# A change to a kernel

A Trainium2 kernel in Tile for eight cores. Each change is traced through the code before it is run; then its result is given, and at the end why.

## The inputs

From the reference program:

~~~python
D_MODEL = 1024
BATCH = 1
SEQ = 1024
DEPTH = 1
CHUNK = 64
EPS = 1e-6
RWKV_HEAD = 64
RWKV_HEADS = 8
RWKV_WIDTH = RWKV_HEADS * RWKV_HEAD
DECAY_LORA = 64
ICLR_LORA = 64
GATE_LORA = 128
GN_EPS = 64e-5
MLSTM_HEADS = 4
MLSTM_DK = 64
MLSTM_DV = 128
MLSTM_QK = MLSTM_HEADS * MLSTM_DK
MLSTM_WIDTH = MLSTM_HEADS * MLSTM_DV
CONV_WIDTH = 4
GATE_SOFTCAP = 15.0
MIX_WIDTH = RWKV_WIDTH + MLSTM_WIDTH
RWKV_COLS = 3 * RWKV_WIDTH + DECAY_LORA + ICLR_LORA + GATE_LORA
MLSTM_COLS = 2 * MLSTM_QK + 2 * MLSTM_WIDTH + 2 * MLSTM_HEADS
IN_COLS = RWKV_COLS + MLSTM_COLS
N_GROUPS = 4
EXPERTS_PER_GROUP = 8
N_EXPERTS = N_GROUPS * EXPERTS_PER_GROUP
TOP_K = 2
D_EXPERT = 256
kernel_name = 'hybrid_rwkv7_mlstm_hmoe_block'
~~~

The reference program's inputs, by name, type and shape, before any split over the cores:

~~~text
x: bfloat16 [1, 1024, 1024]
c: bfloat16 [1, 1024]
ada_w: bfloat16 [1, 1024, 6144]
ada_b: bfloat16 [1, 6144]
mix_norm_w: bfloat16 [1, 1024]
w_in: bfloat16 [1, 1024, 3336]
rwkv_mu: bfloat16 [1, 1792]
rwkv_w0: bfloat16 [1, 512]
rwkv_w_up: bfloat16 [1, 64, 512]
rwkv_a0: bfloat16 [1, 512]
rwkv_a_up: bfloat16 [1, 64, 512]
rwkv_g_up: bfloat16 [1, 128, 512]
rwkv_k_k: bfloat16 [1, 512]
rwkv_k_a: bfloat16 [1, 512]
rwkv_r_k: bfloat16 [1, 8, 64]
rwkv_gn_w: bfloat16 [1, 512]
rwkv_gn_b: bfloat16 [1, 512]
mlstm_conv_w: bfloat16 [1, 4, 512]
mlstm_conv_b: bfloat16 [1, 512]
mlstm_i_b: bfloat16 [1, 4]
mlstm_f_b: bfloat16 [1, 4]
mlstm_hn_w: bfloat16 [1, 512]
w_out: bfloat16 [1, 1024, 1024]
ffn_norm_w: bfloat16 [1, 1024]
moe_w_group: bfloat16 [1, 1024, 4]
moe_b_group: bfloat16 [1, 4]
moe_w_router: bfloat16 [1, 1024, 32]
moe_b_router: bfloat16 [1, 32]
moe_w_gate: bfloat16 [1, 32, 1024, 256]
moe_w_up: bfloat16 [1, 32, 1024, 256]
moe_w_down: bfloat16 [1, 32, 256, 1024]
final_norm_w: bfloat16 [1024]
~~~

## The kernel

This version passes the check below. Parts that the changes do not touch are left out, as marked.

~~~python
import concourse.bass as bass
from concourse import mybir
F32 = mybir.dt.float32
BF = mybir.dt.bfloat16
I32 = mybir.dt.uint32
FH = mybir.dt.float16
ALU = mybir.AluOpType
AF = mybir.ActivationFunctionType
AX = mybir.AxisListType
ALL = ("core_a", "core_b", "hbm")
GROUPS = [list(range(8))]
DECAY_C = 0.6065306597126334
# ... lines 13 to 39 left out
def kernel(tc, ins, outs):
# ... lines 41 to 44 left out
    V, A, G, T, SP = nc.vector, nc.scalar, nc.gpsimd, nc.tensor, nc.sync
# ... lines 46 to 49 left out
    with tc.sbuf_pool(name="const", bufs=1) as cp, tc.sbuf_pool(name="mid", bufs=1) as mp, \
            tc.psum_pool(name="ps", bufs=7) as pp, \
            tc.psum_pool(name="pf", bufs=1) as pfp, \
            tc.tile_pool(name="dram", bufs=1, space=bass.MemoryType.DRAM) as dp:
        def ps(dt=F32, n=512):
            return pp.tile([128, n], dt, name="psb", tag="psb")
        pfill = pfp.tile([128, 512], F32, name="pfill", tag="pfill")
        def fill(n):
            for _ in range(n):
                T.matmul(pfill[:], lhsT=onesb[:], rhs=rmask[:], start=True, stop=True)
# ... lines 60 to 69 left out
        A.activation(out=warm[:, 1:2], in_=warm[:, 0:1], func=AF.Tanh)
# ... lines 71 to 79 left out
        A.dma_start(out=xt[:], in_=ins["x"][0, bass.ds(pid * 128, 128), :])
        for i, n in enumerate(("mix_norm_w", "ffn_norm_w")):
            A.dma_start(out=prA[8 * i:8 + 8 * i, :], in_=rows(ins[n][0]))
        A.dma_start(out=prA[16:22, :], in_=rows(ins["ada_b"][0]))
# ... lines 84 to 93 left out
        for i, n in enumerate(("rwkv_w0", "rwkv_a0", "rwkv_k_k", "rwkv_k_a")):
            SP.dma_start(out=prow[3 + i:4 + i, 0:64], in_=ins[n][0].unsqueeze(0))
        SP.dma_start(out=prow[7:8, 0:64], in_=ins["rwkv_r_k"][0])
        for i, n in enumerate(("rwkv_gn_w", "rwkv_gn_b", "mlstm_hn_w")):
            SP.dma_start(out=prow[8 + i:9 + i, 0:64], in_=ins[n][0].unsqueeze(0))
# ... lines 99 to 104 left out
        SP.dma_start(out=ifb_b[:, 0:1], in_=ins["mlstm_i_b"][0, bass.ds(hid, 1)].unsqueeze(0).to_broadcast([8, 1]))
        SP.dma_start(out=ifb_b[:, 1:2], in_=ins["mlstm_f_b"][0, bass.ds(hid, 1)].unsqueeze(0).to_broadcast([8, 1]))
# ... lines 107 to 118 left out
        G.affine_select(out=ident[:], in_=ident[:], pattern=[[-1, 128]], compare_op=ALU.not_equal,
                        fill=1.0, base=0, channel_multiplier=1)
        identb = ct([128, 128], BF, "identb")
        V.tensor_copy(out=identb[:], in_=ident[:])
# ... lines 123 to 131 left out
        G.affine_select(out=mstr[:, 0, :], in_=bdo[:], pattern=[[1, 128]], compare_op=ALU.is_gt,
                        fill=0.0, base=0, channel_multiplier=-1)
        G.affine_select(out=mstr[:, 1, :], in_=bdo[:], pattern=[[1, 128]], compare_op=ALU.is_ge,
                        fill=0.0, base=0, channel_multiplier=-1)
# ... lines 136 to 138 left out
        V.tensor_copy(out=ident16[:], in_=ident[:])
# ... lines 140 to 142 left out
        for li, b in enumerate(levs):
# ... lines 144 to 146 left out
            G.affine_select(out=v[:, :, 1, :], in_=o[:, :, 1, :], pattern=[[-2 * b, n2], [0, b]],
                            compare_op=ALU.is_ge, fill=0.0, base=0, channel_multiplier=1)
            G.affine_select(out=v[:, :, 1, :], in_=v[:, :, 1, :], pattern=[[2 * b, n2], [0, b]],
                            compare_op=ALU.is_ge, fill=0.0, base=b - 1, channel_multiplier=-1)
        cneg = ct([128, 4, 128], BF, "cneg")
        G.memset(cneg[:], 0.0)
        G.affine_select(out=cneg[:], in_=cneg[:], pattern=[[0, 4], [1, 128]], compare_op=ALU.is_ge,
                        fill=-1e30, base=0, channel_multiplier=-1)
        selb = ct([72, 8, 128], BF, "selb")
        G.memset(selb[:], 0.0)
        for i in range(3):
            G.affine_select(out=selb[32 * i:32 * i + 8], in_=selb[32 * i:32 * i + 8], pattern=[[-1, 8], [0, 128]],
                            compare_op=ALU.not_equal, fill=1.0, base=0, channel_multiplier=1)
# ... lines 160 to 162 left out
        id64 = ct([128, 64], F32, "id64")
        for q in range(2):
            V.tensor_copy(out=id64[64 * q:64 * q + 64, :], in_=ident[64 * q:64 * q + 64, 64 * q:64 * q + 64])
# ... lines 166 to 168 left out
        G.affine_select(out=utri[:], in_=onesb[:], pattern=[[1, 128]], compare_op=ALU.is_gt, fill=0.0, base=0,
                        channel_multiplier=-1)
        iot = ct([128, 128], FH, "iot")
        G.iota(out=iot[:], pattern=[[1, 128]], base=0, channel_multiplier=0, allow_small_or_imprecise_dtypes=True)
        tid = ct([128, 8], F32, "tid")
        G.iota(out=tid[:], pattern=[[128, 8]], base=0, channel_multiplier=1, allow_small_or_imprecise_dtypes=True)
        spare = ct([128, 1], F32, "spare")
        G.iota(out=spare[:], pattern=[[0, 1]], base=1024, channel_multiplier=1, allow_small_or_imprecise_dtypes=True)
# ... lines 177 to 180 left out
        def rstd_of(src, tagp, n, eps, width, mp=None):
            junk = ct([128, 1024], F32, "sqj", mp)
            ss = ct([128, 1], F32, tagp + "ss")
            A.activation(out=junk[:, 0:width], in_=src, func=AF.Square, accum_out=ss[:])
# ... lines 185 to 188 left out
        def x_T(R):
            pt = pp.tile([128, 1024], BF, name="psb", tag="psb")
# ... lines 191 to 197 left out
            else:
                A.copy(out=dst, in_=pv)
        pA = pp.tile([128, 64], BF, name="psb", tag="psb")
        T.transpose(pA[:, 0:8], prC[:], identb[0:8, 0:8])
        cc = ct([128, 8], F32, "cc")
        V.tensor_copy(out=cc[:], in_=pA[:, 0:8])
        sg = ct([128, 8], F32, "sg")
        A.activation(out=sg[:], in_=cc[:], func=AF.Tanh, scale=0.5)
        sc = ct([128, 8], F32, "sc")
        V.tensor_scalar(out=sg[:], in0=sg[:], scalar1=0.5, scalar2=0.5, op0=ALU.mult, op1=ALU.add)
        V.tensor_mul(out=sc[:], in0=sg[:], in1=cc[:])
        def split3(dst, src, tagp):
            V.tensor_copy(out=dst[:, :, 0], in_=src)
            d1 = ct([128, 8], F32, tagp + "d1")
            V.tensor_tensor(out=d1[:], in0=src, in1=dst[:, :, 0], op=ALU.subtract)
            V.tensor_copy(out=dst[:, :, 1], in_=d1[:])
            V.tensor_tensor(out=dst[:, :, 2], in0=d1[:], in1=dst[:, :, 1], op=ALU.subtract)
# ... lines 215 to 218 left out
        pA = pp.tile([128, 64], BF, name="psb", tag="psb")
        T.transpose(pA[:, 0:22], prA[:], identb[0:22, 0:22])
        pcA = ct([128, 22], F32, "pcA")
        V.tensor_copy(out=pcA[:], in_=pA[:, 0:22])
# ... lines 223 to 231 left out
        v8 = lambda c0: wrows[:, c0:c0 + 512].rearrange("p (s f) -> p s f", s=8)
        wse = wsend[:].rearrange("p (h two) f -> p h two f", two=2)
        V.tensor_copy(out=wsend[:, :, 0:64], in_=v8(0))
        V.tensor_copy(out=wsend[:, :, 64:128], in_=v8(512))
        A.copy(out=wsend[:, :, 128:192], in_=v8(1024))
        A.copy(out=wsend[:, :, 192:256], in_=v8(RW + 1024))
        h4 = lambda c0, n: wrows[:, c0:c0 + 4 * n].rearrange("p (h f) -> p h f", h=4)
# ... lines 239 to 244 left out
        A.copy(out=wse[:, :, 0, 384:512], in_=vm4)
        V.tensor_copy(out=wse[:, :, 1, 384:448], in_=vm4[:, :, 64:128])
        modm = ct([128, 7], F32, "modm")
        V.tensor_reduce(out=modm[:, 0:6], in_=pmv.rearrange("p h i c -> p i h c"), axis=AX.XY, op=ALU.add)
        V.tensor_tensor(out=modm[:, 0:6], in0=modm[:, 0:6], in1=pcA[:, 16:22], op=ALU.add)
        V.tensor_copy(out=modm[:, 6:7], in_=r1[:])
        mod = ct([128, 8, 7], F32, "mod")
        exchange(tc, mod[:], modm[:], repeat="R p f -> S p R f")
        V.tensor_copy(out=wse[:, :, 1, 448:512], in_=vm4[:, :, 0:64])
        wrecv = ct([128, 8, 514], BF, "wrecv", ap_)
        exchange(tc, wrecv[:], wsend[:], stream="b", rearrange="R p S f -> S p R f")
# ... lines 256 to 260 left out
        SP.dma_start(out=brow[:, 0:4], in_=ins["moe_b_group"][0:1, :].to_broadcast([128, 4]))
        SP.dma_start(out=brow[:, 4:36], in_=ins["moe_b_router"][0:1, :].to_broadcast([128, 32]))
        fwb = ct([128, 1024], BF, "fwb")
        SP.dma_start(out=fwb[:], in_=ins["final_norm_w"][:].unsqueeze(0).to_broadcast([128, 1024]))
# ... lines 265 to 269 left out
        V.tensor_scalar(out=dg[:, 0, :], in0=ident[:], scalar1=r1[:], scalar2=None, op0=ALU.mult)
        pt = ps()
        T.matmul(pt[:, 0:128], lhsT=ones[:], rhs=dg[:, 0, :], start=True, stop=True)
        A.copy(out=rbo[:], in_=pt[:, 0:128])
# ... lines 274 to 276 left out
        V.tensor_copy(out=modt[:].rearrange("p (r f) -> p r f", r=8), in_=mod[:, :, 0:6])
        modf = modt[:]
        aT = ct([128, 2, 8], F32, "aT")
        for i, off in ((0, 8), (1, 32)):
            V.scalar_tensor_tensor(out=aT[:, i, :], in0=modf[:, off:off + 8], scalar=1.0, in1=pcA[:, 8 * i:8 + 8 * i],
                                   op0=ALU.add, op1=ALU.mult)
        sh3 = ct([128, 8, 3], BF, "sh3")
# ... lines 284 to 300 stand in the diff
            st, sp_ = j == 0, j == 7
            T.matmul(pbB[0:3, 256:512], lhsT=sh3[:, j, :], rhs=wl[:, j, :], start=st, stop=sp_)
        pbA = ps()
        for j in range(8):
            st, sp_ = j == 0, j == 7
            T.matmul(pbA[0:3, 0:384], lhsT=sh3[:, j, :], rhs=wrecv[:, j, 0:384], start=st, stop=sp_)
        pbC = ps()
        for j in range(8):
            st, sp_ = j == 0, j == 7
            T.matmul(pbC[0:3, 0:130], lhsT=sh3[:, j, :], rhs=wrecv[:, j, 384:514], start=st, stop=sp_)
        brl = ct([3, 256], F32, "brl", ae_)
        V.tensor_copy(out=brl[:], in_=pbB[0:3, 256:512])
# ... lines 313 to 316 left out
        A.copy(out=brw[:, 0:384], in_=pbA[0:3, 0:384])
        A.copy(out=brw[:, 384:514], in_=pbC[0:3, 0:130])
        lb = ct([128, 2], F32, "lb")
        V.tensor_copy(out=lb[:], in_=pbc[:, 0:2])
        lsend = ct([128, 2, 128], F32, "lsend", ae_)
        split_w(wrecv, 0, 0, 128)
        for i in range(2):
            p_ = ps()
            for j in range(8):
                for (w_, st, sp_) in ((whi, j == 0, False), (wlo, False, j == 7)):
# ... lines 327 to 344 left out
        def proj(c0, hh):
            p_ = ps()
            for j in range(8):
                for (w_, st, sp_) in ((whi, j == 0, False), (wlo, False, j == 7)):
                    T.matmul(p_[:], lhsT=w_[:, j, c0:c0 + 128], rhs=xT[:, j, 512 * hh:512 * hh + 512], start=st, stop=sp_)
# ... lines 350 to 364 left out
        def proj_qk():
# ... lines 366 to 370 left out
            V.tensor_copy(out=qraw[:, 0:3], in_=nfb[:, 4:5].to_broadcast([128, 3]))
        def proj_vm():
            for R in range(8):
                p_ = ps()
                for j in range(8):
                    for (w_, st, sp_) in ((whi, j == 0, False), (wlo, False, j == 7)):
# ... lines 377 to 380 left out
        def misc_a():
# ... lines 382 to 384 left out
            G.dma_start(out=part[:, :].rearrange("(r p) f -> p r f", p=128), in_=zb[:].unsqueeze(1).to_broadcast([128, 9, 1024]))
# ... lines 386 to 392 left out
        def misc_b():
            mrw = ct([128, 4, 8], F32, "mrw")
            V.tensor_copy(out=mrw[:, 0, :], in_=modf[:, 16:24])
            V.tensor_copy(out=mrw[:, 1, :], in_=aT[:, 1, :])
            V.tensor_copy(out=mrw[:, 2, :], in_=modf[:, 24:32])
            V.tensor_copy(out=mrw[:, 3, :], in_=modf[:, 40:48])
            pmr = ps()
            T.transpose(pmr[0:32, 0:128], mrw[:].rearrange("p a j -> p (a j)"), ident[:])
            mrt = ct([32, 128], F32, "mrt", mp)
            A.copy(out=mrt[:], in_=pmr[0:32, 0:128])
            mdr = dp.tile([4, 1024], F32, name="mdr")
            SP.dma_start(out=mdr[:, :].rearrange("a (j p) -> (a j) p", p=128), in_=mrt[:])
            return mrw, mdr
        def late_rows():
            gm = mp.tile([128, 2, 1024], F32, name="rowgm", tag="lrecv")
            shr = mp.tile([128, 1024], F32, name="rowsh", tag="oraw")
            gfr = mp.tile([128, 1024], F32, name="rowgf", tag="qraw")
            SP.dma_start(out=gm[:], in_=mdr[0:2, :].unsqueeze(0).to_broadcast([128, 2, 1024]))
            SP.dma_start(out=shr[:], in_=mdr[2:3, :].to_broadcast([128, 1024]))
            SP.dma_start(out=gfr[:], in_=mdr[3:4, :].to_broadcast([128, 1024]))
            return gm, shr, gfr
        def router_w():
# ... lines 415 to 417 left out
            G.tensor_tensor(out=wra[:], in0=wr32[:], in1=aT[:, 1, :].unsqueeze(2).to_broadcast([128, 8, 36]), op=ALU.mult)
            return wr32, wra
        def router_rows(wr32):
            pl = ps()
            for j in range(8):
                T.matmul(pl[:, 0:36], lhsT=mrw[:, 2, j:j + 1].to_broadcast([128, 128]), rhs=wr32[:, j, :],
# ... lines 424 to 426 left out
        mx = tc.sbuf_pool(name="mix", bufs=1, reuse_waits="tile")
# ... lines 428 to 430 left out
        SHARE = {"PTe": "at", "Pe": "bt", "Qe": "kt", "Qh": "bh", "P2": "kh", "Q2": "sq", "RHS": "lw", "SA": "lg", "DT32": "qsg", "UW": "shtmpf", "qtm": "shtmpf", "rkp": "sq", "PT": "sig", "WM": "cs",
                 "X": "csp", "D": "rn", "DT": "kkn", "AT16": "eGm", "yr": "eG", "kw": "kr", "yc0": "rr", "yc1": "km"}
# ... lines 433 to 435 left out
        S_ = {}
        def shift(t, i, name):
            o = xt_([128, 512], name)
            tm = pools[-1].tile([128, 512], F32, name="shtmp", tag="shtmp", bufs=2)
            A.activation(out=tm[:], in_=t[:, 1:513], func=AF.Identity, scale=om(i), bias=fb[:, i:i + 1])
            V.scalar_tensor_tensor(out=o[:], in0=t[:, 0:512], scalar=col(i), in1=tm[:], op0=ALU.mult, op1=ALU.add)
            return o
        def shift_full(src, i, name):
            o = xt_([128, 8, 128], name)
            tmp = xt_([128, 8, 128], "shtmpf")
            A.activation(out=tmp[:], in_=src, func=AF.Identity, scale=om(i))
            V.scalar_tensor_tensor(out=o[:, :, 1:128], in0=src[:, :, 0:127], scalar=col(i), in1=tmp[:, :, 1:128],
                                   op0=ALU.mult, op1=ALU.add)
            V.scalar_tensor_tensor(out=o[:, 1:8, 0], in0=src[:, 0:7, 127], scalar=col(i), in1=tmp[:, 1:8, 0],
# ... lines 450 to 454 left out
        idb = ident[:].unsqueeze(1).to_broadcast([128, 8, 128])
        id16b = ident16[:].unsqueeze(1).to_broadcast([128, 8, 128])
        def rw_prep():
# ... lines 458 to 468 left out
            kr = shift(pad["k"], 1, "kr")
            sq = xt_([128, 512], "sq")
            A.activation(out=sq[:], in_=kr[:], func=AF.Square, scale=k_k)
            sig = xt_([128, 512], "sig")
            A.activation(out=sig[:], in_=pw[:], func=AF.Tanh, bias=w0h, scale=0.5)
            V.tensor_scalar(out=sig[:], in0=sig[:], scalar1=0.5, scalar2=0.5, op0=ALU.mult, op1=ALU.add)
            at = xt_([128, 512], "at")
            A.activation(out=at[:], in_=pa[:], func=AF.Tanh, bias=a0h, scale=0.5)
            rr = shift(pad["r"], 0, "rr")
            yield
            pn = ps()
# ... lines 480 to 485 stand in the diff
            V.tensor_tensor(out=csp[:], in0=cs[:], in1=sig[:], op=ALU.subtract)
            km = xt_([128, 512], "km")
            V.tensor_scalar(out=km[:], in0=at[:], scalar1=kah, scalar2=kao[:], op0=ALU.mult, op1=ALU.add)
            V.tensor_mul(out=km[:], in0=km[:], in1=kr[:])
            rkp = xt_([128, 512], "rkp")
            V.scalar_tensor_tensor(out=rkp[:], in0=rr[:], scalar=r_k, in1=km[:], op0=ALU.mult, op1=ALU.mult)
            S_.update(locals())
            yield
            pb = ps()
            T.matmul(pb[:], lhsT=bdo[:], rhs=rkp[:], start=True, stop=True)
            yield
            vr = shift(pad["v"], 2, "vr")
            bon = xt_([128, 512], "bon")
            V.tensor_tensor(out=bon[:], in0=vr[:], in1=pb[:], op=ALU.mult)
# ... lines 500 to 509 stand in the diff
            A.activation(out=eGm[:], in_=cs[:], func=AF.Exp, scale=DECAY_C)
            A.activation(out=csp[:], in_=csp[:], func=AF.Exp, scale=-DECAY_C)
            eG = xt_([128, 512], "eG")
            A.activation(out=eG[:], in_=cs[:], func=AF.Exp, scale=-DECAY_C)
            KR = xt_([128, 4, 2, 128], "KR")
            bt = xt_([128, 512], "bt")
            V.scalar_tensor_tensor(out=bt[:], in0=at[:], scalar=1.0, in1=kkn[:], op0=ALU.add, op1=ALU.mult)
            V.scalar_tensor_tensor(out=bt[:], in0=bt[:], scalar=0.5, in1=eGm[:], op0=ALU.mult, op1=ALU.mult)
            V.tensor_tensor(out=KR[:, :, 0, :], in0=v4(kkn), in1=v4(csp), op=ALU.mult)
            V.tensor_tensor(out=KR[:, :, 1, :], in0=v4(rr), in1=v4(eG), op=ALU.mult)
            kt = xt_([128, 512], "kt")
            V.tensor_mul(out=kt[:], in0=km[:], in1=eGm[:])
            gC = c8(eG)[:, :, 63:64].to_broadcast([128, 8, 64])
# ... lines 523 to 525 left out
            G.tensor_tensor(out=c8(kh), in0=c8(kt), in1=gC, op=ALU.mult)
            S_.update(locals())
            yield
            eC = xt_([128, 8], "eC")
            for q in range(2):
                for hf in range(2):
                    V.tensor_copy(out=eC[64 * q:64 * q + 64, 4 * hf:4 * hf + 4], in_=c8(eG)[64 * hf:64 * hf + 64, q::2, 63])
            eCe = xt_([128, 8], "eCe")
# ... lines 534 to 543 stand in the diff
        def rw_main():
            KR, bt, kt, bh, kh, vr = (S_[n] for n in ("KR", "bt", "kt", "bh", "kh", "vr"))
            AT = xt_([128, 8, 2, 128], "AT")
            AK = xt_([128, 8, 2, 128], "AK")
            TM = xt_([128, 8, 4, 64], "TM")
            AT16 = xt_([128, 8, 128], "AT16", FH)
            for k in range(4):
                pr2, pt2 = [ps(), ps()], [ps(), ps()]
                HF = [slice(0, 64), slice(64, 128)]
                C_ = slice(128 * k, 128 * k + 128)
                for i, src in enumerate((bt, kt)):
                    for hf in range(2):
                        P_ = HF[hf]
                        T.matmul(pr2[hf][:, 256 * i:256 * i + 256], lhsT=src[P_, C_],
                                 rhs=KR[P_, k, :, :].rearrange("p a t -> p (a t)"), start=True, stop=True)
                for i in range(4):
                    for hf in range(2):
                        P_ = HF[hf]
                        srct = (KR[P_, k, 0, :], bh[P_, C_], kh[P_, C_], vr[P_, C_])[i]
                        T.transpose(pt2[hf][:, 64 * i:64 * i + 64], srct, ident[P_, P_])
                for hf in range(2):
                    b = 4 * hf + k
                    V.tensor_tensor(out=AT[:, b], in0=pr2[hf][:, 0:256].rearrange("p (a t) -> p a t", a=2), in1=mstr[:], op=ALU.mult)
# ... lines 567 to 574 stand in the diff
            X = xt_([128, 8, 128], "X", FH)
            DT32 = xt_([128, 8, 128], "DT32")
            lmb = lambda lv: ltm[:, lv, :].unsqueeze(1).to_broadcast([128, 8, 128])
            V.tensor_tensor(out=DT[:], in0=AT16[:], in1=lmb(0), op=ALU.mult)
            V.tensor_tensor(out=DT[:], in0=DT[:], in1=id16b, op=ALU.add)
            V.tensor_tensor(out=LT[:], in0=AT16[:], in1=lmb(1), op=ALU.mult)
            fl = lambda t, q: t[:, 4 * q:4 * q + 4].rearrange("p b t -> p (b t)")
            pd0 = pp.tile([128, 1024], FH, name="psb", tag="psb")
            for b in range(8):
                T.transpose(pd0[:, 128 * b:128 * b + 128], DT[:, b], ident16[:])
            A.copy(out=fl(D, 0), in_=pd0[:, 0:512])
            V.tensor_copy(out=fl(D, 1), in_=pd0[:, 512:1024])
            yield
            RHS = xt_([128, 8, 128], "RHS")
            p1 = ps()
            for lv in range(1, 6):
                b_ = levs[lv]
                half = lambda t, h: t.rearrange("p (k h b) -> p k h b", h=2, b=b_)[:, :, h, :]
# ... lines 593 to 599 stand in the diff
                for q in range(2):
                    bs = range(4 * q, 4 * q + 4)
                    px = ps()
                    for i, b in enumerate(bs):
                        T.matmul(px[:, 128 * i:128 * i + 128], lhsT=LT[:, b], rhs=D[:, b], start=True, stop=True)
                    A.copy(out=fl(X, q), in_=px[:])
                if lv < 5:
# ... lines 607 to 614 stand in the diff
                for q in range(2):
                    bs = range(4 * q, 4 * q + 4)
                    pd = ps()
                    pv = lambda c0: pd[:, c0:c0 + 256].rearrange("p (a k b) -> p a k b", a=4, b=b_)
                    if lv < 5:
                        for i, b in enumerate(bs):
                            T.matmul(pd[:, 64 * i:64 * i + 64], lhsT=DT[:, b], rhs=half(X[:, b], 0), start=True, stop=True)
                    for i, b in enumerate(bs):
                        T.matmul(pd[:, 256 + 64 * i:320 + 64 * i], lhsT=X[:, b], rhs=half(DT[:, b], 1), start=True, stop=True)
                    if lv < 5:
                        V.tensor_tensor(out=halfq(D, q, 0), in0=halfq(D, q, 0), in1=pv(0), op=ALU.add)
                    V.tensor_tensor(out=halfq(DT if lv < 5 else DT32, q, 1), in0=halfq(DT, q, 1), in1=pv(256), op=ALU.add)
                if lv < 5:
                    LT = LTn
# ... lines 629 to 631 left out
            UW = xt_([128, 8, 128], "UW")
            for q in range(2):
# ... lines 634 to 637 left out
                A.copy(out=fl(SA, q), in_=px[:])
            yield
            for q in range(2):
                bs = range(4 * q, 4 * q + 4)
                px = ps()
                for i, b in enumerate(bs):
                    T.matmul(px[:, 128 * i:128 * i + 128], lhsT=AT[:, b, 0, :], rhs=SA[:, b], start=True, stop=True)
                V.tensor_tensor(out=fl(RS, q), in0=fl(RHS, q), in1=px[:], op=ALU.subtract)
# ... lines 646 to 653 left out
            WM = xt_([128, 4, 128], "WM")
# ... lines 655 to 664 left out
            dE, dEe = S_["dE"], S_["dEe"]
# ... lines 666 to 676 left out
            V.tensor_tensor(out=Pe[O_], in0=dEe[O_], in1=b3(pe_)[O_], op=ALU.add)
            V.tensor_tensor(out=PT[O_], in0=dE[O_], in1=b3(po_)[O_], op=ALU.add)
            A.copy(out=Qe[O_], in_=b3(pq_)[O_])
            for q in range(2):
                h_, s_ = slice(64 * q, 64 * q + 64), slice(4 * q, 4 * q + 4)
                V.tensor_tensor(out=PTe[h_, s_], in0=dEe[h_, s_], in1=b3(pr_)[h_, s_], op=ALU.add)
            p3 = ps()
            for b in range(8):
                k = b % 4
                T.matmul(p3[hr(b), 128 * k:128 * k + 128], lhsT=UW[:, b, 64:128], rhs=AT[:, b, 1, :],
# ... lines 687 to 692 left out
            for q in range(2):
                h_, s_ = slice(64 * q, 64 * q + 64), slice(4 * q, 4 * q + 4)
                A.copy(out=P2[h_, s_], in_=b3(p2a)[h_, s_])
                V.tensor_copy(out=Q2[h_, s_], in_=b3(p2b)[h_, s_])
            A.copy(out=Qh[0:64, 0:4], in_=Qe[O_, 0:4])
            A.copy(out=Qh[64:128, 4:8], in_=Qe[O_, 4:8])
            S_.update(locals())
            yield
        def rw_chain():
            WM, P2, Q2, PTe, Qh, hr, AT, AK, UW, TM, KR, p3 = (S_[n] for n in ("WM", "P2", "Q2", "PTe", "Qh", "hr", "AT", "AK", "UW", "TM", "KR", "p3"))
# ... lines 703 to 707 left out
            S_.update(locals())
            for q in range(2):
                po = ps()
                h_ = hr(4 * q)
                for b in range(4 * q, 4 * q + 4):
# ... lines 713 to 720 left out
                    T.matmul(yo, lhsT=AT[:, b, 1, :], rhs=UW[:, b, 0:64], start=(b % 4 == 0), stop=False)
# ... lines 722 to 742 left out
        def rs_all():
            mv, msc = S_["mv"], S_["msc"]
# ... lines 745 to 754 left out
            S_["grs"] = t[:, 3, 0:8]
        def ml_prep():
            qk = xt_([128, 1024], "qk")
            A.activation(out=qk[:], in_=qraw[:, 3:1027], func=AF.Identity, scale=cvw[:, 3:4], bias=cvb[:, 1:2])
            qsg = xt_([128, 1024], "qsg")
            qtm = xt_([128, 1024], "qtm")
            for d in (1, 2, 3):
                tm = (qsg, qtm, qsg)[d - 1]
                A.activation(out=tm[:], in_=qraw[:, 3 - d:1027 - d], func=AF.Copy, scale=cvw[:, 3 - d:4 - d])
                G.tensor_tensor(out=qk[:], in0=qk[:], in1=tm[:], op=ALU.add)
                yield
            A.activation(out=qtm[:], in_=qk[:], func=AF.Tanh, scale=0.5)
            G.tensor_tensor(out=qtm[:], in0=qtm[:], in1=qk[:], op=ALU.mult)
            yield
            G.tensor_tensor(out=qk[:], in0=qtm[:], in1=qk[:], op=ALU.add)
            yield
            q8 = qk[0:64, :].rearrange("p (c t) -> p c t", t=128)
            kq = xt_([64, 8, 128], "kq")
            A.copy(out=kq[:].rearrange("p c t -> p (c t)"), in_=qk[64:128])
            S_["q8"], S_["kq"] = q8, kq
            yield
        def ml_gates():
# ... lines 777 to 780 left out
            for g_ in range(2):
                A.activation(out=gates[:, g_, :], in_=gp[0:8, 128 * g_:128 * g_ + 128], func=AF.Tanh,
                             scale=1.0 / 15.0, bias=ifb[:, g_:g_ + 1])
            V.memset(VG[:, :, 128:129], 1.0)
            lf = xt_([8, 128], "lf")
            A.activation(out=lf[:], in_=gates[:, 1, :], func=AF.Exp, scale=-15.0)
            S_["gates"], S_["lf"] = gates, lf
        def ml_osg():
            osg = S_["osg"] = xt_([128, 1024], "osg")
            A.activation(out=osg[64:128], in_=oraw[64:128, :], func=AF.Tanh, bias=fbh[64:128, :], scale=0.5)
            G.tensor_scalar(out=osg[64:128], in0=osg[64:128], scalar1=1.0, scalar2=None, op0=ALU.add)
        def ml_ln():
            lf = S_["lf"]
            A.activation(out=lf[:], in_=lf[:], func=AF.Ln, bias=1.0)
        def ml_gt():
            lg = shift_full(lrecv[:, :, 1, :], 12, "lg")
            lgf = S_["lgf"] = lg[:].rearrange("p r t -> p (r t)")
            A.activation(out=lgf, in_=lgf, func=AF.Tanh, scale=0.5)
            G.tensor_scalar(out=lgf, in0=lgf, scalar1=0.5, scalar2=0.5, op0=ALU.mult, op1=ALU.add)
            for _ in range(4):
                yield
            pgt = ps()
            for hf in range(2):
                T.matmul(pgt[64 * hf:64 * hf + 64, :], lhsT=gu[:], rhs=S_["lgf"][:, 512 * hf:512 * hf + 512], start=True, stop=True)
            gt = S_["gt"] = xt_([128, 512], "gt")
            A.copy(out=gt[:], in_=pgt[:])
            yield
        def ml_main():
            gates = S_["gates"]
            li = xt_([8, 128], "li")
            V.tensor_scalar(out=li[:], in0=gates[:, 0, :], scalar1=15.0, scalar2=None, op0=ALU.mult)
            lf = S_["lf"]
# ... lines 813 to 828 left out
            V.tensor_tensor(out=cwr[:], in0=cwr[:], in1=grow[:, 3, :], op=ALU.subtract)
# ... lines 830 to 843 left out
            V.scalar_tensor_tensor(out=gq[:, 0, :], in0=gb[:, 0, :], scalar=-LN32, in1=mrow[:], op0=ALU.add, op1=ALU.subtract)
            V.tensor_tensor(out=gq[:, 4, :], in0=li[:], in1=gb[:, 0, :], op=ALU.subtract)
            yield
            V.tensor_scalar(out=gq[:, 1, :], in0=gq[:, 4, :], scalar1=gb[:, 0, 127:128], scalar2=m0c[:, 1:2],
                            op0=ALU.add, op1=ALU.subtract)
            V.tensor_scalar(out=gq[:, 2, :], in0=mrow[:], scalar1=-1.0, scalar2=None, op0=ALU.mult)
            V.tensor_scalar(out=gq[:, 3, :], in0=gq[:, 0, :], scalar1=m0c[:, 0:1], scalar2=None, op0=ALU.add)
            yield
            g2 = xt_([8, 2, 128], "g2")
            V.tensor_copy(out=g2[:, 0, :], in_=gq[:, 0, :])
# ... lines 854 to 859 stand in the diff
            grx = xt_([72, 8, 128], "grx", BF)
            V.tensor_tensor(out=grx[:], in0=selb[:], in1=gp3[:, 0, :].unsqueeze(1).to_broadcast([72, 8, 128]), op=ALU.mult)
            pq = ps()
            for i in range(3):
                T.transpose(pq[:, 8 * i:8 * i + 8], gq[:, 1 + i, :], ident[0:8, 0:8])
            gT = xt_([128, 3, 8], "gT")
            A.activation(out=gT[:].rearrange("p a c -> p (a c)"), in_=pq[:, 0:24], func=AF.Exp)
# ... lines 867 to 875 left out
            q8, kq = S_["q8"], S_["kq"]
# ... lines 877 to 880 left out
            V.tensor_tensor(out=kw[:], in0=pk[:].rearrange("p (c k) -> p c k", k=64),
                            in1=gT[:, 0, :].unsqueeze(2).to_broadcast([128, 8, 64]), op=ALU.mult)
# ... lines 883 to 900 left out
            def outp(c):
# ... lines 902 to 904 left out
                A.copy(out=num[:, c, :], in_=p5[:, 0:129])
# ... lines 906 to 908 left out
            S_["num"], S_["msc"] = num, msc
# ... lines 910 to 925 left out
        def weave(*gens):
            gens = list(gens)
            while gens:
                for g in list(gens):
                    try:
                        next(g)
                    except StopIteration:
                        gens.remove(g)
        def chain(g1, g2, n):
            yield from g1
            for _ in range(n):
                yield next(g2, None)
        def run(g, n=100):
            for _ in range(n):
                next(g, None)
        rp, pvo, pvm, pqk, rp2 = rw_prep(), proj_vo(), proj_vm(), proj_qk(), rw_prep2()
# ... lines 942 to 949 left out
            for q in range(4):
                T.matmul(prb[hh][:, 128 * q:128 * q + 128], lhsT=ones[:], rhs=dg[:, 4 * hh + q, :], start=True, stop=True)
        for hh in range(2):
            A.copy(out=rb[:, 512 * hh:512 * hh + 512], in_=prb[hh][:])
        fb = ct([128, 5], F32, "fb")
        V.tensor_copy(out=fb[:], in_=pbf[:, 0:5])
        nfb = ct([128, 5], F32, "nfb")
# ... lines 957 to 963 stand in the diff
        T.transpose(pP[:, 0:18], prow[:], identb[0:18, 0:18])
        pcol = ct([128, 18], F32, "pcol")
        V.tensor_copy(out=pcol[:], in_=pP[:, 0:18])
        pom = ct([128, 18], F32, "pom")
        V.tensor_scalar(out=pom[:], in0=pcol[:], scalar1=-1.0, scalar2=1.0, op0=ALU.mult, op1=ALU.add)
        col = lambda i: pcol[:, i:i + 1]
        om = lambda i: pom[:, i:i + 1]
# ... lines 971 to 973 left out
        V.tensor_scalar(out=ph[:], in0=pcol[:], scalar1=0.5, scalar2=None, op0=ALU.mult)
        w0h, a0h, kah, hnh = (ph[:, i:i + 1] for i in (3, 4, 6, 10))
        kao = ct([128, 1], F32, "kao")
        V.tensor_scalar(out=kao[:], in0=kah, scalar1=-1.0, scalar2=1.0, op0=ALU.mult, op1=ALU.add)
        ifb = ct([8, 2], F32, "ifb")
        V.tensor_scalar(out=ifb[:], in0=ifb_b[:], scalar1=1.0 / 15.0, scalar2=None, op0=ALU.mult)
        wa = ct([128, 64], F32, "wa")
        V.tensor_copy(out=wa[:], in_=wa_b[:])
        gu = ct([128, 64], F32, "gu")
        V.tensor_copy(out=gu[:], in_=gu_b[:])
        cvb = ct([128, 2], F32, "cvb")
        V.tensor_reduce(out=cvb[:, 0:1], in_=cvw[:, 0:4], axis=AX.X, op=ALU.add)
        V.scalar_tensor_tensor(out=cvb[:, 1:2], in0=cvb[:, 0:1], scalar=fb[:, 4:5], in1=cvw[:, 4:5], op0=ALU.mult, op1=ALU.add)
        fbh = ct([128, 1], F32, "fbh")
        V.tensor_scalar(out=fbh[:], in0=fb[:, 3:4], scalar1=0.5, scalar2=None, op0=ALU.mult)
        prk.append(proj(0, 1))
        fold(prk[0], 0, pad["r"], 0)
        fold(prk[0], 64, pad["k"], 0)
        run(rp, 1)
        fold(prk[1], 0, pad["r"], 1)
# ... lines 994 to 1046 stand in the diff
            grs = S_["grs"]
            osv = osg[:].rearrange("p (b t) -> p b t", t=128)
            P_ = slice(64 * q, 64 * q + 64)
            p1 = ps()
            for k in range(4):
                b = 4 * q + k
                yn = pools[-1].tile([128, 128], F32, name="yn", tag="yn", bufs=6)
                V.tensor_scalar(out=yn[:, 0:64], in0=yb[q][:, 64 * k:64 * k + 64], scalar1=mv[:, b, 0:1], scalar2=grs[:, b:b + 1],
                                op0=ALU.subtract, op1=ALU.mult)
                A.activation(out=yn[:, 64:128], in_=num[:, b, 0:64], func=AF.Copy, scale=msc[:, 5, b:b + 1])
                T.transpose(p1[:, 128 * k:128 * k + 128], yn[:], ident[:])
            return p1
        def assemble2(q, p1):
            gt, bon, osg = (S_[n] for n in ("gt", "bon", "osg"))
# ... lines 1061 to 1064 left out
            A.activation(out=yc[:], in_=p1[0:64, :], func=AF.Identity, scale=gn_w[0:64, :], bias=gn_b[0:64, :])
# ... lines 1066 to 1070 left out
        for _ in range(8):
            next(rch, None)
            next(mlg, None)
        run(mlg)
        run(rch)
        rs_all()
        fill(6)
# ... lines 1078 to 1093 left out
        fill(6)
        for h in range(2):
            r_ = slice(4 * h, 4 * h + 4)
            A.copy(out=yhi[:, r_], in_=yrecv[:, r_])
            V.tensor_tensor(out=ylo[:, r_], in0=yrecv[:, r_], in1=yhi[:, r_], op=ALU.subtract)
        V.tensor_copy(out=wgu[0:1, 0:2, 0, 0:1], in_=yrecv[0:1, 0:2, 0:1])
        V.tensor_copy(out=wgu[0:1, 0:2, 0, 256:257], in_=yrecv[0:1, 0:2, 0:1])
        V.tensor_copy(out=wdn[0:1, 0:2, 0, 0:1], in_=yrecv[0:1, 0:2, 0:1])
# ... lines 1102 to 1118 left out
        for hh in range(2):
            sl = slice(512 * hh, 512 * hh + 512)
            V.tensor_tensor(out=xm[:, sl], in0=rowgm[:, 0, sl], in1=pws[hh][:], op=ALU.mult)
# ... lines 1122 to 1127 left out
            A.copy(out=xmT[:, 4 * hh + 2:4 * hh + 4].rearrange("p j t -> p (j t)"), in_=pt[:, 256:512])
        lrow = ct([128, 36], F32, "lrow")
        V.tensor_tensor(out=lrow[:], in0=plr[:, 0:36], in1=brow[:], op=ALU.add)
# ... lines 1131 to 1136 left out
        V.tensor_tensor(out=xa[:], in0=xm[:], in1=rowgm[:, 1, :], op=ALU.mult)
# ... lines 1138 to 1141 left out
        V.scalar_tensor_tensor(out=lgt[:], in0=pl[:, 0:36], scalar=r2, in1=lrow[:], op0=ALU.mult, op1=ALU.add)
        htok = ct([128, 1024], BF, "htok", lp_)
        V.scalar_tensor_tensor(out=htok[:], in0=xa[:], scalar=r2, in1=shr[:], op0=ALU.mult, op1=ALU.add)
# ... lines 1145 to 1147 left out
        V.tensor_reduce(out=gmx[:, 0:1], in_=lgt[:, 0:4], axis=AX.X, op=ALU.max)
        V.tensor_scalar(out=gmx[:, 1:2], in0=gmx[:, 0:1], scalar1=-1.0, scalar2=None, op0=ALU.mult)
        gex = ct([128, 4], F32, "gex")
        A.activation(out=gex[:], in_=lgt[:, 0:4], func=AF.Exp, bias=gmx[:, 1:2], accum_out=gmx[:, 2:3])
        V.reciprocal(out=gmx[:, 3:4], in_=gmx[:, 2:3])
        goh = ct([128, 4], F32, "goh")
        V.tensor_scalar(out=goh[:], in0=lgt[:, 0:4], scalar1=gmx[:, 0:1], scalar2=None, op0=ALU.is_equal)
        gcum = ct([128, 4], F32, "gcum")
        V.tensor_tensor_scan(out=gcum[:], data0=ones[:, 0:4], data1=goh[:], initial=0.0, op0=ALU.mult, op1=ALU.add)
        V.tensor_scalar(out=gcum[:], in0=gcum[:], scalar1=1.0, scalar2=None, op0=ALU.is_equal)
        V.tensor_mul(out=goh[:], in0=goh[:], in1=gcum[:])
        el = ct([128, 4, 8], F32, "el")
        V.tensor_tensor(out=el[:], in0=lgt[:, 4:36].rearrange("p (g e) -> p g e", g=4),
                        in1=goh[:].unsqueeze(2).to_broadcast([128, 4, 8]), op=ALU.mult)
        selt = ct([128, 8], F32, "selt")
        V.tensor_reduce(out=selt[:], in_=el[:].rearrange("p g e -> p e g"), axis=AX.X, op=ALU.add)
        top = ct([128, 8], F32, "top")
        V.max(out=top[:], in_=selt[:])
# ... lines 1166 to 1168 left out
        V.tensor_scalar(out=oh[:, 0, :], in0=selt[:], scalar1=top[:, 0:1], scalar2=None, op0=ALU.is_equal)
        V.tensor_tensor_scan(out=cum[:], data0=ones[:, 0:8], data1=oh[:, 0, :], initial=0.0, op0=ALU.mult, op1=ALU.add)
        V.scalar_tensor_tensor(out=oh[:, 0, :], in0=cum[:], scalar=1.0, in1=oh[:, 0, :], op0=ALU.is_equal, op1=ALU.mult)
        V.tensor_scalar(out=rest[:], in0=oh[:, 0, :], scalar1=-1.0, scalar2=1.0, op0=ALU.mult, op1=ALU.add)
        V.scalar_tensor_tensor(out=oh[:, 1, :], in0=selt[:], scalar=top[:, 1:2], in1=rest[:], op0=ALU.is_equal, op1=ALU.mult)
        V.tensor_tensor_scan(out=cum[:], data0=ones[:, 0:8], data1=oh[:, 1, :], initial=0.0, op0=ALU.mult, op1=ALU.add)
        V.scalar_tensor_tensor(out=oh[:, 1, :], in0=cum[:], scalar=1.0, in1=oh[:, 1, :], op0=ALU.is_equal, op1=ALU.mult)
        tw = ct([128, 4], F32, "tw")
        V.tensor_tensor(out=tw[:, 0:1], in0=top[:, 1:2], in1=top[:, 0:1], op=ALU.subtract)
        A.activation(out=tw[:, 1:2], in_=tw[:, 0:1], func=AF.Exp)
        V.tensor_scalar(out=tw[:, 2:3], in0=tw[:, 1:2], scalar1=1.0, scalar2=None, op0=ALU.add)
        V.reciprocal(out=tw[:, 2:3], in_=tw[:, 2:3])
        V.scalar_tensor_tensor(out=tw[:, 2:3], in0=tw[:, 2:3], scalar=0.5, in1=gmx[:, 3:4], op0=ALU.mult, op1=ALU.mult)
# ... lines 1182 to 1186 left out
        V.tensor_tensor(out=comb[:], in0=goh[:].unsqueeze(2).to_broadcast([128, 4, 8]),
                        in1=wi[:].unsqueeze(1).to_broadcast([128, 4, 8]), op=ALU.mult)
# ... lines 1189 to 1197 left out
        V.tensor_tensor(out=exb[:], in0=inc[:], in1=m32[:], op=ALU.subtract)
# ... lines 1199 to 1203 left out
        V.tensor_copy(out=tk[:, :, :, 0], in_=tid[:].unsqueeze(2).to_broadcast([128, 8, 4]))
        V.tensor_copy(out=tk[:, :, :, 1], in_=call[:])
        V.tensor_tensor(out=tk[:, :, :, 2], in0=call[:], in1=tk[:, :, :, 1], op=ALU.subtract)
# ... lines 1207 to 1223 left out
        def chunk(ep, hook=None):
            et = lambda shape, dt, n, e: ep.tile(shape, dt, name=n, tag="%s%d" % (n, e))
            xgs, cwts, igs, sls = [], [], [], []
            for e in range(4):
                oh_ = ep.tile([128, 8, 128], BF, name="oh_", tag="oh_", bufs=3)
                V.tensor_tensor(out=oh_[:], in0=iot[:].unsqueeze(1).to_broadcast([128, 8, 128]),
                                in1=pos16[:, e, :].unsqueeze(2).to_broadcast([128, 8, 128]), op=ALU.is_equal)
# ... lines 1231 to 1242 left out
            for e in range(4):
                sl, cwt, ig = sls[e], cwts[e], igs[e]
                V.tensor_tensor(out=cwt[:], in0=sl[:, 1:2], in1=sl[:, 2:3], op=ALU.add)
                V.scalar_tensor_tensor(out=sl[:, 3:4], in0=sl[:, 3:4], scalar=spare[:], in1=spare[:],
                                       op0=ALU.mult, op1=ALU.subtract)
                V.tensor_tensor(out=ig[:, 1:2], in0=sl[:, 0:1], in1=sl[:, 3:4], op=ALU.subtract)
            if hook:
                hook()
            def front(e):
# ... lines 1252 to 1256 left out
                A.copy(out=xgT[:, 512:1024], in_=px[:, 512:1024])
                return xgT
            def gateup(e, xgT):
# ... lines 1260 to 1265 left out
                A.activation(out=sg_[:], in_=ph[:, 0:256], func=AF.Tanh, scale=0.5)
# ... lines 1267 to 1270 left out
            def down(e, ac):
                ye = ep.tile([128, 1024], BF, name="ye", tag="xg%d" % e)
                for hh in range(2):
# ... lines 1274 to 1279 left out
                    else:
                        A.activation(out=ye[:, 512:1024], in_=po[:], func=AF.Copy, scale=cwts[e][:])
# ... lines 1282 to 1304 left out
        for hh in range(2):
# ... lines 1306 to 1309 left out
            V.tensor_tensor(out=x2[:, sl], in0=gfr[:, sl], in1=pt[:], op=ALU.mult)
# ... lines 1311 to 1324 left out
~~~

## The check

Each version is built for the chip and then run in the instruction-level simulator with its race detector on. The run must end, and the outputs must be finite and agree with the reference within bounds. A version can fail by a data race, a semaphore race, a deadlock, NaN or inf, wrong values, a read of memory that it has not written, or a refusal by the build. The simulator fills memory that was never written with NaN and refuses most reads of bytes that still belong to an earlier tile. Tile gives a tile its slot at its first write; tiles of one tag take their slots in the order in which the code first writes them, while other ready work may be reordered; a deadlock over slots is found when the kernel is built.

## Change 1, to the kernel above

~~~diff
--- before.py
+++ after.py
@@ -284,17 +284,17 @@
         split3(sh3, modf[:, 0:8], "sh")
         whi = ct([128, 8, 770], BF, "whi", ap_)
         wlo = ct([128, 8, 770], FH, "wlo", ap_)
+        def split_w(src, s0, c0, n, js=range(8)):
+            for j in js:
+                A.activation(out=whi[:, j, c0:c0 + n], in_=src[:, j, s0:s0 + n], func=AF.Copy, scale=aT[:, 0, j:j + 1])
+                V.scalar_tensor_tensor(out=wlo[:, j, c0:c0 + n], in0=src[:, j, s0:s0 + n], scalar=aT[:, 0, j:j + 1],
+                                       in1=whi[:, j, c0:c0 + n], op0=ALU.mult, op1=ALU.subtract)
         def split_pool(src, s0, c0, n):
             tmp = mp.tile([128, 8, n], F32, name="spt", tag="ysend")
             for j in range(8):
                 A.activation(out=whi[:, j, c0:c0 + n], in_=src[:, j, s0:s0 + n], func=AF.Copy, scale=aT[:, 0, j:j + 1])
             G.tensor_tensor(out=tmp[:], in0=src[:, :, s0:s0 + n], in1=aT[:, 0, :].unsqueeze(2).to_broadcast([128, 8, n]), op=ALU.mult)
             G.tensor_tensor(out=wlo[:, :, c0:c0 + n], in0=tmp[:], in1=whi[:, :, c0:c0 + n], op=ALU.subtract)
-        def split_w(src, s0, c0, n, js=range(8)):
-            for j in js:
-                A.activation(out=whi[:, j, c0:c0 + n], in_=src[:, j, s0:s0 + n], func=AF.Copy, scale=aT[:, 0, j:j + 1])
-                V.scalar_tensor_tensor(out=wlo[:, j, c0:c0 + n], in0=src[:, j, s0:s0 + n], scalar=aT[:, 0, j:j + 1],
-                                       in1=whi[:, j, c0:c0 + n], op0=ALU.mult, op1=ALU.subtract)
         split_w(wl, 0, 514, 256)
         pbB = ps()
         for j in range(8):
@@ -480,6 +480,8 @@
             T.matmul(pn[:], lhsT=bdo[:], rhs=sq[:], start=True, stop=True)
             rn = xt_([128, 512], "rn")
             V.tensor_scalar(out=rn[:], in0=pn[:], scalar1=1e-24, scalar2=None, op0=ALU.max)
+            S_.update(locals())
+            yield
             cs = xt_([128, 512], "cs")
             V.tensor_tensor_scan(out=cs[:], data0=rmask[:], data1=sig[:], initial=0.0, op0=ALU.mult, op1=ALU.add)
             csp = xt_([128, 512], "csp")
@@ -500,10 +502,11 @@
             S_.update(locals())
             yield
         def rw_prep2():
-            kr, rr, at, cs, csp, km, rn = (S_[n] for n in ("kr", "rr", "at", "cs", "csp", "km", "rn"))
+            rn = S_["rn"]
             A.activation(out=rn[:], in_=rn[:], func=AF.Ln)
             A.activation(out=rn[:], in_=rn[:], func=AF.Exp, scale=-0.5)
             yield
+            kr, rr, at, cs, csp, km = (S_[n] for n in ("kr", "rr", "at", "cs", "csp", "km"))
             kkn = xt_([128, 512], "kkn")
             V.scalar_tensor_tensor(out=kkn[:], in0=kr[:], scalar=k_k, in1=rn[:], op0=ALU.mult, op1=ALU.mult)
             eGm = xt_([128, 512], "eGm")
@@ -534,10 +537,10 @@
             V.tensor_copy(out=eCe[0:64, :], in_=eC[0:64, :])
             V.tensor_copy(out=eCe[64:128, :], in_=eC[0:64, :])
             dEe = xt_([128, 8, 64], "dEe")
-            G.tensor_tensor(out=dEe[:], in0=id64[:].unsqueeze(1).to_broadcast([128, 8, 64]),
+            V.tensor_tensor(out=dEe[:], in0=id64[:].unsqueeze(1).to_broadcast([128, 8, 64]),
                             in1=eCe[:].unsqueeze(2).to_broadcast([128, 8, 64]), op=ALU.mult)
             dE = xt_([128, 8, 64], "dE")
-            G.tensor_tensor(out=dE[:], in0=id64[:].unsqueeze(1).to_broadcast([128, 8, 64]),
+            V.tensor_tensor(out=dE[:], in0=id64[:].unsqueeze(1).to_broadcast([128, 8, 64]),
                             in1=eC[:].unsqueeze(2).to_broadcast([128, 8, 64]), op=ALU.mult)
             S_.update(locals())
             yield
@@ -567,8 +570,8 @@
                     V.tensor_tensor(out=AK[:, b], in0=pr2[hf][:, 256:512].rearrange("p (a t) -> p a t", a=2), in1=mstr[:], op=ALU.mult)
                     A.copy(out=TM[:, b].rearrange("p i c -> p (i c)"), in_=pt2[hf][:, 0:256])
                 yield
-            for q in range(2):
-                V.tensor_copy(out=AT16[:, 4 * q:4 * q + 4], in_=AT[:, 4 * q:4 * q + 4, 0, :])
+            V.tensor_copy(out=AT16[:, 0:4], in_=AT[:, 0:4, 0, :])
+            A.copy(out=AT16[:, 4:8], in_=AT[:, 4:8, 0, :])
             D = xt_([128, 8, 128], "D", FH)
             DT = xt_([128, 8, 128], "DT", FH)
             LT = pools[-1].tile([128, 8, 128], FH, name="LT", tag="LT", bufs=2)
@@ -593,7 +596,7 @@
                 halfq = lambda t, q, h: t[:, 4 * q:4 * q + 4].rearrange("p a (k h b) -> p a k h b", h=2, b=b_)[:, :, :, h, :]
                 if lv < 5:
                     LTn = pools[-1].tile([128, 8, 128], FH, name="LT", tag="LT", bufs=2)
-                    (V if lv == 1 else G).tensor_tensor(out=LTn[:], in0=AT16[:], in1=lmb(lv + 1), op=ALU.mult)
+                    V.tensor_tensor(out=LTn[:], in0=AT16[:], in1=lmb(lv + 1), op=ALU.mult)
                 else:
                     G.tensor_copy(out=DT32[:].rearrange("p a (k h b) -> p (a k) h b", h=2, b=b_)[:, :, 0, :],
                                   in_=DT[:].rearrange("p a (k h b) -> p (a k) h b", h=2, b=b_)[:, :, 0, :])
@@ -607,8 +610,8 @@
                     for b in (2 * lv - 2, 2 * lv - 1):
                         T.matmul(p1[:, 64 * b:64 * b + 64], lhsT=AK[:, b, 0, :], rhs=TM[:, b, 3, :], start=True, stop=True)
                 yield
-                if lv == 3:
-                    G.tensor_tensor(out=AT[:, :, 0, :], in0=AT[:, :, 0, :], in1=idb, op=ALU.add)
+                if lv == 5:
+                    V.tensor_tensor(out=AT[:, :, 0, :], in0=AT[:, :, 0, :], in1=idb, op=ALU.add)
                 if lv == 5:
                     A.mul(out=RHS[:, :, 0:64], in_=p1[:].rearrange("p (b c) -> p b c", c=64), mul=-1.0)
                     A.mul(out=RHS[:, :, 64:128], in_=TM[:, :, 0, :], mul=-1.0)
@@ -854,6 +857,8 @@
             V.tensor_copy(out=g2[:, 1, :], in_=gq[:, 4, :])
             for i in range(3):
                 V.tensor_copy(out=gp3[32 * i:32 * i + 8], in_=g2[:])
+                if i == 1:
+                    yield
                 if i < 2:
                     V.tensor_tensor(out=g2[:], in0=g2[:], in1=gp3[32 * i:32 * i + 8], op=ALU.subtract)
             yield
@@ -957,7 +962,7 @@
         V.tensor_scalar(out=nfb[:], in0=fb[:], scalar1=-1.0, scalar2=None, op0=ALU.mult)
         vmb = ct([128, 130], F32, "vmb")
         V.tensor_copy(out=vmb[:], in_=pbv[:, 0:130])
-        split_w(wrecv, 128, 128, 128)
+        split_w(wrecv, 256, 256, 128)
         prk = [proj(0, 0)]
         V.tensor_copy(out=prow[0:11, 64:128], in_=prow[0:11, 0:64])
         pP = pp.tile([128, 64], BF, name="psb", tag="psb")
@@ -994,53 +999,59 @@
         fold(prk[1], 64, pad["k"], 1)
         run(rp, 1)
         split_w(wrecv, 384, 384, 130)
+        split_pool(wrecv, 128, 128, 128)
         edge(pad["r"], 0)
         edge(pad["k"], 1)
         run(rp, 1)
-        split_pool(wrecv, 256, 256, 128)
-        run(pvo, 1)
+        mlp, mlg, mgt = ml_prep(), ml_main(), ml_gt()
+        run(pqk, 1)
+        run(rp, 1)
+        run(pqk)
+        run(rp2, 1)
+        run(rp, 1)
+        run(mlp, 2)
+        run(pvm, 4)
         wout = misc_a()
-        run(rp, 1)
         run(rp2, 1)
         run(pvm)
-        run(rp2, 1)
-        run(pvo)
         ml_gates()
         ml_ln()
         A.activation(out=warm[:, 1:2], in_=warm[:, 0:1], func=AF.Exp)
+        run(mlp, 1)
+        run(pvo, 1)
+        run(mlg, 1)
+        run(rp, 1)
+        run(pvo)
         run(rp)
+        run(mlg, 1)
         ml_osg()
-        mlp, mlg, mgt = ml_prep(), ml_main(), ml_gt()
-        run(mgt, 1)
-        run(pqk, 1)
-        run(mlg, 1)
-        run(pqk)
-        run(mlg, 1)
-        run(mlp, 1)
         sA.__exit__(None, None, None)
         mx2 = tc.sbuf_pool(name="mix2", bufs=1, reuse_waits="tile", side="right")
         pools.append(mx2.__enter__())
         rwm = rw_main()
         ysend = ct([128, 8, 128], F32, "ysend", mp)
-        for _ in range(4):
-            next(rwm, None)
-            next(mlp, None)
-        fill(12)
+        run(rwm, 4)
+        fill(10)
         run(rwm, 1)
-        run(rp2)
-        mrw, mdr = misc_b()
-        rowgm, shr, gfr = late_rows()
         for i in range(10):
             next(rwm, None)
-            next(mlg, None)
-            fill(1)
+            if i == 1:
+                run(rp2)
+                mrw, mdr = misc_b()
+                rowgm, shr, gfr = late_rows()
+            else:
+                next(mlg, None)
             if i % 2 == 0:
                 next(mlp, None)
-                next(mgt, None)
+            if i == 5:
+                run(mgt, 1)
+            if i == 8:
+                run(mgt)
         A.activation(out=warm[:, 1:2], in_=ones[0:1, 0:1], func=AF.Sqrt)
         wr32, wra = router_w()
         for _ in range(5):
             next(rwm, None)
+            next(mlg, None)
             next(mlg, None)
         def assemble1(q):
             gt, bon, osg, yb, mv, num, msc = (S_[n] for n in ("gt", "bon", "osg", "yb", "mv", "num", "msc"))
~~~

### Trace

1. Hunks in order.
- `split_w` is defined before `split_pool`; bodies unchanged.
- `rw_prep` gets `S_.update(locals())` and `yield` after `rn`; `rw_prep2` reads only `rn` first and the other six names after its first yield.
- `dEe`, `dE`, all `LTn` and the `AT[:, :, 0, :]` identity add go from G to V; the add moves from `lv == 3` to `lv == 5`. Half of `AT16` is copied on A.
- `ml_main` gets a yield inside the `gp3` loop.
- `whi`/`wlo` columns 256:384 are now split by `split_w`, and 128:256 by `split_pool` (tile `spt`, tag "ysend").
- The driver order changes: qk, vm, then vo; `ml_prep` earlier; `misc_b`/`late_rows` at `i == 1`; `ml_gt` at `i == 5` and `i == 8`; fewer `fill` calls.

2. Weight columns. `wsend` puts r,k in 0:128, v in 128:192, o in 192:256 and vm from 384. That leaves 256:384 for qk. `run(pqk, 1)` follows `split_w(wrecv, 256, 256, 128)`, and `run(pvm, 4)` follows the 384 split. `run(pvo, 1)` follows `split_pool(wrecv, 128, 128, 128)`. The column numbers inside the projections are left out, but this order matches the layout. `tmp` is [128,8,128] F32 as before, with tag "ysend"; the real `ysend` is first written later, so spt still comes before ysend in the tag order. G reads only SBUF operands.

3. Does each `rw_prep` step find its inputs? Steps 1 and 2 end at unprinted yields; step 3, after `edge`, ends after `rr` (the old call order fits this count). Step 4 now makes `pn`, `rn`, updates `S_` and yields. `run(rp2, 1)` then finds `S_["rn"]`. Step 5 makes `cs`, `csp`, `km`, `rkp` and updates `S_`. The second `run(rp2, 1)`, after `run(pvm, 4)` and `misc_a()`, then finds kr, rr, at, cs, csp, km. Step 6 is the `pb` matmul; `run(pvo)` fills `pad["v"]`; `run(rp)` then reads it in `vr`. `pb` holds one of seven "psb" slots while vo allocates one more. Every name is set before use.

4. `csp` is overwritten in place by `A.activation(out=csp[:], in_=csp[:], ...)` in rp2 step 2. Its producer `V.tensor_tensor(out=csp[:], ...)` is in rp step 5, earlier. The order is tracked by tile, so it holds.

5. `rw_main` needs KR, bt, kt, bh, kh (rp2 step 2) and vr (`run(rp)`), all before `run(rwm, 4)`. `S_["dE"], S_["dEe"]` come from `run(rp2)` at `i == 1`; their read stands past the level loop. With one `i` per yield and at least one yield in each of five levels, that read is later than `i == 1`.

6. Engine changes. `dEe`, `dE`, `LTn` and the identity add take SBUF operands starting at partition 0, which V may do. `A.copy(out=AT16[:, 4:8], ...)` writes FH into SBUF, also legal. The AT add: AT16 is copied from AT before the levels, and `lhsT=AT[:, b, 0, :]` with `SA` is after level 5. Levels 1 to 5 use AT16, AK, TM, D, DT, X, LT, not the first half of AT. Moving the add from level 3 to level 5 is neutral in value.

7. `LT` has bufs=2: level lv reads LT while LTn is written, then `LT = LTn`. On V instead of G the same dependencies stand.

8. `ml_prep` early. It reads `qraw`, filled by `run(pqk)` before `run(mlp, 2)`. Tag order on "shtmpf" among these three: now `qtm` (d=2), then shift_full's `tmp` at `i == 5`, then UW. `qtm` is last read by the add at `i == 2` (steps: 2, 1, then i=0 tanh, i=2 add, i=4 kq). So `tmp` waits only on work that needs nothing from it. `qsg` is last read at d=3, before DT32 (tag "qsg") is first written in level 5.

9. Does `ml_main` read `S_["q8"]` too early? q8 is set at `i == 4`, after that trip's `next(mlg)`. mlg steps: 2 before the loop, then i=0: 3, i=2: 4, i=3: 5, i=4: 6, i=5: 7. The printed yields after the unprinted part number four (gq, gq, mid gp3, end gp3), so with h unprinted yields the read is in step h+5 or later. It is safe for h of 2 or more, or for h of 1 with a yield in lines 867 to 875. Those lines are left out; no fault can be shown. The added yield itself helps by one step.

10. `late_rows()` at `i == 1` takes tag "lrecv" for `rowgm`, yet `ml_gt` reads `lrecv[:, :, 1, :]` only at `i == 5`. Is that a read of overwritten bytes, or a cycle? A slot is given at the first write and a release depends on all accessors of the earlier tile, so the `gm` DMA must wait for the two-part read in `shift_full`. For a cycle, that read would have to wait on `gm`. It needs lrecv, `tmp` (step 8, after `qtm`) and `lg`. None comes from `gm`; the printed uses of `rowgm` are in the `xm` and `xa` multiplies far later. "oraw" and "qraw" were last read by `ml_osg` and by d=3, before the loop. The DMA sits on SP, while the lg reads run on A and V, so SP waiting does not hold them. Other ready work may pass a first write that has no slot. It closes as a delay of the DMA.

11. Tag "lg": SA shares it, so the safe order is lg written and read before SA in code. SA follows the level loop. In the old order `pgt` read lg at `i == 6`, with lg written far earlier. Now lg is written at `i == 5` and read at `i == 8`. If each level has two yields, SA falls after the ten trips, which the count of 10 suits; with one yield SA would have come at `i == 5`, ahead of the old `pgt` at `i == 6`, with `px` tiles blocking `pgt` in the psb order. The yield in lines 629 to 631 is not printed; the passing order speaks for a late SA, but does not prove it past `i == 8`.

12. PSUM: `pmr`, `pgt`, `pq` each take one psb slot briefly while `p1` is held across levels; seven slots cover this. Removed `fill` calls only wrote `pfill`. `S_["gt"]` is set by `run(mgt)` at `i == 8`, before `assemble1`. `ml_ln` and `ml_gates` precede `run(mlg, 1)`.

13. Weighing. No printed line gives a certain fault. The riskiest new access is the `lrecv` read after `rowgm` is requested; the tracked accessors in `shift_full(lrecv[:, :, 1, :], 12, "lg")` hold the DMA back, with no path from the DMA to that read. The remaining doubts are the unprinted yields of steps 9 and 11. The forecast is a pass.

Verdict before the run: it passes the check (chance of passing: 69 in 100).

### Result

The version passed the check.

## Why change 1 passed

A near version deadlocked:

~~~text
concourse.bass_interp.DeadlockException: Deadlock detected!
Tile shtmpf_1075 (needed by I-1076, InstActivation from kernel.py::446) is waiting for a slot of tag 'shtmpf' (without tag= or offset=, a tile's tag is its name) of pool 'mix' (bufs=1); all of that tag's slots are held by qtm_816.
Tile psb_1116 (needed by I-1122, InstMatmult from kernel.py::566) is waiting for a slot of tag 'psb' (without tag= or offset=, a tile's tag is its name) of pool 'ps' (bufs=7); all of that tag's slots are held by psb_1091, psb_1092, psb_1093, psb_1094, psb_1113, psb_1114, psb_1115.
If the tiles on a line above must be live at the same time, raise bufs= for their tag or give some of them another tag.
[cut]
~~~

From that version to this one:

~~~diff
--- before.py
+++ after.py
@@ -1026,5 +1026,4 @@
         run(mlg, 1)
         ml_osg()
-        run(mgt, 1)
         sA.__exit__(None, None, None)
         mx2 = tc.sbuf_pool(name="mix2", bufs=1, reuse_waits="tile", side="right")
@@ -1045,5 +1044,8 @@
             if i % 2 == 0:
                 next(mlp, None)
-                next(mgt, None)
+            if i == 5:
+                run(mgt, 1)
+            if i == 8:
+                run(mgt)
         A.activation(out=warm[:, 1:2], in_=ones[0:1, 0:1], func=AF.Sqrt)
         wr32, wra = router_w()
~~~

The easiest place to break is the tag "shtmpf" in pool "mix", which has one slot. `SHARE` gives it to `qtm`, and `shift_full` puts its own `tmp` there.

`ml_prep` writes `qtm` first at d=2. It uses it again in the later Tanh on A, in the multiply on G and in the last add on G. After three `mlp` steps those uses still lie ahead: the Tanh and multiply come at `i == 0`, the add at `i == 2`.

The near version called `run(mgt, 1)` right after `ml_osg()`, so `tmp`'s write on A stood in the code before the Tanh and needed the slot that `qtm` held. The message says so: "Tile shtmpf_1075 ... held by qtm_816". Likely the Tanh and the `A.copy` into `TM` then stayed behind that write on A. The copies read `pt2`; `pr2` is read on V, where the `shift_full` operations that read `tmp` stood ahead. So two trips of `rw_main`, with four tiles and three, likely filled all 7 psb slots, the second line.

This version has `if i == 5:` / `run(mgt, 1)`, after the last `qtm` read at `i == 2`. The slot rule comes from the message and the code: a one-slot tag's earlier tile must finish all its uses before the next tile's first write can run.

On a chip. No chip run of this version is shown, and a pass in the simulator leaves that open.

The trace in hindsight. The forecast was right. Step 8 decided it: it found the shared tag, the order `qtm`, `tmp`, UW, and the last `qtm` read at `i == 2` against `tmp` at `i == 5`. The recount agrees.

One detail of step 1 is false: by `(V if lv == 1 else G)` the `LTn` of level 1 was already on V, so not all `LTn` moved from G. Nothing rested on it.

Step 10's "Other ready work may pass a first write that has no slot" was not needed; the near message suggests it did not hold there for the work on A behind that blocked write. The DMA there is on SP, apart from the reads on A and V.

Steps 9 and 11 rested on unprinted yields. The pass settles that `S_["q8"]` was set in time and that "lg" and SA were not in a cycle.

To carry over. When a generator's step that first writes a tile of a one-slot tag is moved, count the driver's steps to the last use of the tag's earlier tile, and check that no use of that tile, on any engine, that stands later in the code than the moved write has to wait for that write or for work held behind it.
